# A change to a kernel

A Trainium2 kernel in raw Bass. Each change is traced through the code before it is run; then its result is given, and at the end why.

## The inputs

From the reference program:

~~~python
D_MODEL = 1024
BATCH = 1
SEQ = 256
DEPTH = 2
DEC_BATCH = 8
DEC_SEQ = 8
PAST_LEN = 2048
PAGE_SIZE = 128
N_META = 16
GDN_HEADS = 4
GDN_DK = 128
GDN_DV = 128
GDN_QK_W = GDN_HEADS * GDN_DK
GDN_V_W = GDN_HEADS * GDN_DV
GDN_CONV = 4
GDN_CONV_CH = 2 * GDN_QK_W + GDN_V_W
CHUNK = 64
SC_CH = D_MODEL - GDN_V_W
SC_CONV = 3
D_FF = 2816
NORM_EPS = 1e-6
L2_EPS = 1e-6
OFF_Q = 0
OFF_K = OFF_Q + GDN_QK_W
OFF_V = OFF_K + GDN_QK_W
OFF_Z = OFF_V + GDN_V_W
OFF_BETA = OFF_Z + GDN_V_W
OFF_A = OFF_BETA + GDN_HEADS
OFF_B = OFF_A + GDN_HEADS
OFF_C = OFF_B + SC_CH
OFF_H = OFF_C + SC_CH
PROJ_W = OFF_H + SC_CH
kernel_name = "hymba_gdn_shortconv_macaron_step"
_drawn_inputs = setup_inputs
def setup_inputs(seed: int = 0) -> dict:
    key = jax.random.key(seed)
    ks = jax.random.split(key, 20)
    nrm = jax.random.normal
    dt = jnp.exp(jax.random.uniform(ks[9], (DEPTH, GDN_HEADS), minval=math.log(1e-3), maxval=math.log(1e-1)))
    return {
        "x_prompt": nrm(ks[0], (BATCH, SEQ, D_MODEL), jnp.float32),
        "x_sample": nrm(ks[1], (DEC_BATCH, DEC_SEQ, D_MODEL), jnp.float32),
        "state_gdn": 0.1 * nrm(ks[2], (DEPTH, DEC_BATCH, GDN_HEADS, GDN_DK, GDN_DV), jnp.float32),
        "cache_gdn_conv": nrm(ks[3], (DEPTH, DEC_BATCH, GDN_CONV - 1, GDN_CONV_CH), jnp.float32),
        "cache_sconv": nrm(ks[4], (DEPTH, DEC_BATCH, SC_CONV - 1, SC_CH), jnp.float32),
        "meta_tokens": nrm(ks[5], (N_META, D_MODEL), jnp.float32),
        "w_in": nrm(ks[6], (DEPTH, D_MODEL, PROJ_W), jnp.float32) * D_MODEL ** -0.5,
        "w_out": nrm(ks[7], (DEPTH, D_MODEL, D_MODEL), jnp.float32) * D_MODEL ** -0.5,
        "conv_gdn": nrm(ks[8], (DEPTH, GDN_CONV, GDN_CONV_CH), jnp.float32) * GDN_CONV ** -0.5,
        "conv_sc": nrm(ks[10], (DEPTH, SC_CONV, SC_CH), jnp.float32) * SC_CONV ** -0.5,
        "a_log": jnp.log(jax.random.uniform(ks[11], (DEPTH, GDN_HEADS), minval=1.0, maxval=16.0)),
        "dt_bias": dt + jnp.log(-jnp.expm1(-dt)),
        "gdn_norm": 1.0 + 0.01 * nrm(ks[12], (DEPTH, GDN_DV), jnp.float32),
        "norm_gains": 1.0 + 0.01 * nrm(ks[13], (DEPTH, 6, D_MODEL), jnp.float32),
        "ffn1_gate": nrm(ks[14], (DEPTH, D_MODEL, D_FF), jnp.float32) * D_MODEL ** -0.5,
        "ffn1_up": nrm(ks[15], (DEPTH, D_MODEL, D_FF), jnp.float32) * D_MODEL ** -0.5,
        "ffn1_down": nrm(ks[16], (DEPTH, D_FF, D_MODEL), jnp.float32) * D_FF ** -0.5,
        "ffn2_gate": nrm(ks[17], (DEPTH, D_MODEL, D_FF), jnp.float32) * D_MODEL ** -0.5,
        "ffn2_up": nrm(ks[18], (DEPTH, D_MODEL, D_FF), jnp.float32) * D_MODEL ** -0.5,
        "ffn2_down": nrm(ks[19], (DEPTH, D_FF, D_MODEL), jnp.float32) * D_FF ** -0.5,
    }
def setup_inputs(seed=0):
    import zlib
    import numpy as np
    out = dict(_drawn_inputs(seed))
    spreads = {}
    factors = {}
    for name, (base, spread) in spreads.items():
        noise = np.random.default_rng([zlib.crc32(name.encode()), seed]).standard_normal(out[name].shape)
        drawn = base * np.exp(spread * noise) if base else spread * noise
        out[name] = jnp.asarray(drawn.astype(out[name].dtype))
    for name, factor in factors.items():
        out[name] = (out[name] * factor).astype(out[name].dtype)
    return out
~~~

## The kernel

This version passes the check below. Parts that the changes do not touch are left out, as marked.

~~~python
import itertools
from contextlib import ExitStack
import numpy as np
import concourse.bass as bass
from concourse import mybir
F32 = mybir.dt.float32
F32R = mybir.dt.float32r
ALU = mybir.AluOpType
ACT = mybir.ActivationFunctionType
AXIS = mybir.AxisListType
P = 128
DEPTH = 2
D_MODEL = 1024
KT = D_MODEL // P
HEADS = 4
N_PROMPT, N_META = 256, 16
SEQS, SEQ_T = 8, 8
N_SAMPLE = SEQS * SEQ_T
# ... lines 19 to 21 left out
C_TILE = 2
# ... lines 23 to 33 left out
G_LEN, S_LEN = G_SEQ0 + SEQS * G_STEP, S_SEQ0 + SEQS * S_STEP
N_UP, N_DOWN, N_IN, N_OUT = FT, 2 * KT, 14, 4
# ... lines 36 to 54 left out
SMALL_MASKS = ["pair", "ident", "lv2", "lv4", "lv8", "lv8_meta", "lv16"]
LEVELS = {0: [2, 4, 8, 16, 32, 64], 1: [2, 4, 8, 16, 32, 64], 2: [2, 4, 8]}
ORDER = [2, 0, 1]
PARTS = 3
PART_KT = [(0, 3), (3, 6), (6, KT)]
LAG = 2
PER_SLOT = 2
NO_PRODUCTS = ("unit", "nt", "o_inv", "o_low", "spread", "key_hi", "key_lo", "key_twin", "val_hi", "val_lo", "val_twin", "mirror", "place", "o_scale")
# ... lines 63 to 69 stand in the diff
for n in range(4):
    TILES += [("c", n), ("h", n)]
TILE_OF = {tile: i for i, tile in enumerate(TILES)}
HALVED = {c for c in range(CHUNKS) if not any(at <= c < at + N_DOWN for at in AT_DOWN)}
PIECE = list(itertools.accumulate([2 if c in HALVED else 1 for c in range(CHUNKS)], initial=0))
def end_of_chunk(c):
    if c < AT_IN:
# ... lines 77 to 82 left out
def delta_stages():
    after = {("kst",): [(("vt", C_TILE), LAG)]}
    for n, t in enumerate(ORDER):
# ... lines 86 to 89 left out
        for m in levels:
            after["x", t, m] = [(("nt", t), 1) if m == 2 else (("y", t, m // 2), LAG)]
            if m == SQUARE:
                after["place", t] = [(("mirror", t, m // 2), 1)]
            if m == 2 * SQUARE:
                after["x", t, m].append((("place", t), 1))
                after["yt", t, m] = [(("x", t, m), LAG)]
                continue
            after["y", t, m] = [(("x", t, m), LAG)]
# ... lines 99 to 106 left out
        read = ("ks", t) if n > 0 else ("kst",)
# ... lines 108 to 118 left out
    for half in range(2):
# ... lines 120 to 126 left out
    for k, (h, half) in enumerate(pairs):
# ... lines 128 to 137 left out
def mixer_steps():
# ... lines 139 to 141 left out
    slot_work = [[] for _ in range(end)]
# ... lines 143 to 155 left out
    for i in range(2 * HEADS):
# ... lines 157 to 159 left out
        slot_work[rows_at[i]].append(("sq_sum", i))
        if i + 2 < 2 * HEADS and rows_at[i] >= (conv_at[i + 2] + 2 if i + 2 in conv_at else 0):
            slot_work[rows_at[i]].append(("sq", i + 2))
            sq_at[i + 2] = rows_at[i]
    for i, at in conv_at.items():
        slot_work[at] += [("tap", tile[i]), ("conv", tile[i])]
        slot_work[at + 1].append(("silu", tile[i]))
        if i < 2 * HEADS and sq_at[i] > rows_at[i - 2]:
            slot_work[sq_at[i]].append(("sq", i))
    scores_at = rows_at[2 * HEADS - 1] + 1
    slot_work[scores_at].append(("norms",))
    for n, t in enumerate(ORDER):
        slot_work[scores_at + 2 * n].append(("qk", t))
        slot_work[scores_at + 2 * n + 1].append(("kk", t))
    for i in range(QKV_T + 4, tiles - 1):
        if (i - QKV_T - 8) % 2:
            slot_work[(i + 1 - first) * PARTS] += [("tap", i), ("conv", i)]
    for n in range(4):
        at = (TILE_OF["z", n] + 1 - first) * PARTS
        slot_work[max(at, gates_at + 4)].append(("silu", TILE_OF["z", n]))
    silu_end = conv_at[QKV_T - 1] + 1
    slot_work[silu_end + 1].append(("key_norms",))
    for i in range(first, tiles - 1):
        if i % 2:
            at = (i + 1 - first) * PARTS
            slot_work[at].insert(0, ("hi", i // 2, 0))
# ... lines 186 to 193 stand in the diff
    after = delta_stages()
    followers = {name: [] for name in after}
    for name, before in after.items():
        for other, lag in before:
# ... lines 198 to 204 stand in the diff
        return max([path(other) + max(lag, 1) for other, lag in followers[name]], default=0)
    left = sorted(after, key=lambda name: -path(name))
    at = {}
    def fill(now):
        chosen, products = [], 0
        for name in list(left):
            if products + (name[0] not in NO_PRODUCTS) <= PER_SLOT and now >= earliest.get(name, 0) and \
                    all(other in at and at[other] + lag <= now for other, lag in after[name]):
                chosen.append([name])
# ... lines 214 to 218 left out
    for now in range(end):
        i, p = first + now // PARTS, now % PARTS
        steps.append(("part", i, p))
        if p == PARTS - 1:
            steps.append(("evac", i))
        fillers = fill(now)
        ahead = [work for work in fillers[:1] if work[0][0] not in BEHIND]
        steps += sum(ahead, []) + slot_work[now] + sum(fillers[len(ahead):], [])
    now, tail = end, [("finish",)]
    while left:
        assert now < end + 20
        steps += sum(fill(now), [])
        if tail:
            steps.append(tail.pop())
        now += 1
    steps += tail + [("out_o", 0), ("out_o", 1), ("out_o", 2), ("out", 0), ("out", 1), ("out_o", 3)]
    return steps + [("out", m) for m in range(2, KT)]
# ... lines 236 to 242 stand in the diff
    for step in mixer_steps():
        if step[0] in EVACUATED_BY and step != ("o", C_TILE):
            order.append(step)
            engine = EVACUATED_BY[step[0]]
            left_psum[step] = (engine, n[engine])
            n[engine] += 1
    return order, left_psum, n
class Signal:
    def __init__(self, sem, per_layer=0, by=1):
        self.sem, self.per, self.by = sem, per_layer, by
    def at(self, n, layer=0):
        return (layer * self.per + n + 1) * self.by
class Chain:
    def __init__(self, engine, sem):
        self.engine, self.sem, self.n = engine, sem, 0
    def step(self, ins):
        ins.then_inc(self.sem, 1)
        self.n += 1
        self.engine.wait_ge(self.sem, self.n)
def decoder_trunk(nc, io):
    ctx = ExitStack()
    with ctx:
# ... lines 265 to 273 left out
        def sb(name, shape, dt=F32):
            return place(name, shape, dt, region(size(shape)))
        def stack(at, *specs):
            out = []
            for name, shape, dt in specs:
                out.append(place(name, shape, dt, at))
                at += (size(shape) + 31) // 32 * 32
            return out, at
        X = sb("X", [P, KT, T])
        XH = sb("XH", [P, KT, TP], F32R)
        XL = sb("XL", [P, KT, TP], F32R)
# ... lines 285 to 287 left out
        WH = [sb(f"WH{i}", [P, A_LEN], F32R) for i in range(SLOTS)]
        W8R = sb("W8R", [P, KT * 8])
        W8X = sb("W8X", [P, KT, 4 * HEADS], F32R)
        SEQ_S = sb("SEQ_S", [P, SEQS, HEADS, P])
        PR_S = sb("PR_S", [P, HEADS, P])
        PAR_ALL = sb("PAR_ALL", [P, DEPTH, N_PAR])
        HALF_G = sb("HALF_G", [P, DEPTH, 2, KT])
        EPSC = sb("EPSC", [P, 2])
        HIST_G = sb("HIST_G", [P, DEPTH, QKV_T, SEQS, G_HIST])
        HIST_S = sb("HIST_S", [P, DEPTH, 4, SEQS, S_HIST])
# ... lines 298 to 303 stand in the diff
        sq_at = region(3 * TP * 4)
        (SQX0, SQX1, ACCY), sq_end = stack(sq_at, ("SQX0", [P, TP], F32), ("SQX1", [P, TP], F32), ("ACCY", [P, TP], F32))
        (XM0, XM1), xm_end = stack(sq_at, ("XM0", [P, HEADS, P], F32), ("XM1", [P, HEADS, P], F32))
        SQX = [SQX0, SQX1]
        assert xm_end <= sq_end - (TP - T) * 4
        SQY = [sb(f"SQY{i}", [P, TP]) for i in range(2)]
        ACCX = sb("ACCX", [P, TP])
        TMP = [sb(f"TMP{i}", [P, T]) for i in range(2)]
        RC = sb("RC", [P, 4, TT])
        NEW_G = sb("NEW_G", [P, QKV_T, 1 + SEQS, G_HIST])
        NEW_S = sb("NEW_S", [P, 4, 1 + SEQS, S_HIST])
        TOK = sb("TOK", [P, 16, TT, HEADS])
        B8 = sb("B8", [P, TT, 2 * HEADS])
        NEG_A = sb("NEG_A", [P, DEPTH, HEADS])
        SEQ_EL = sb("SEQ_EL", [P, HEADS, SEQS + 1])
        SEQ_GB = sb("SEQ_GB", [P, HEADS, SEQS + 1])
        SSQ = sb("SSQ", [P, TT, 2 * HEADS])
# ... lines 321 to 324 left out
        (EXT,), at = stack(e_end - size([P, 2 * HEADS, G_LEN]), ("EXT", [P, QKV_T, G_LEN], F32))
        (OH, _, OL), _ = stack(at, ("OH", [P, HEADS, TP], F32R), ("OV", [P, HEADS, TP], F32),
                                  ("OL", [P, HEADS, TP], F32R))
        (QKV, UEXT, ZS, BY, QKM), at = stack(
            at, ("QKV", [P, QKV_T, TP], F32), ("UEXT", [P, 4, S_LEN], F32), ("ZS", [P, HEADS, T], F32),
            ("BY", [P, 4, T], F32), ("QKM", [P, TT, HEADS, P], F32))
# ... lines 331 to 348 left out
        (VS, CV0, CV1, RB2), at = stack(g_at, ("VS", [P, TT, HEADS, P], F32), ("CV0", [P, G_LEN], F32),
                                   ("CV1", [P, G_LEN], F32), ("RB2", [P, T], F32))
# ... lines 351 to 356 left out
        (DA, EGB, KST), at = stack(y_at, ("DA", [P, TT, HEADS, P], F32), ("EGB", [P, HEADS, P], F32),
                                   ("KST", [P, HEADS, P], F32))
# ... lines 359 to 365 left out
        NVP = DA
        PS = ctx.enter_context(nc.psum_tensor("PS", [P, 8, 512], F32))
        GROUP_ORDER, LEFT_PSUM, N_EVAC = delta_groups()
        GROUP_INDEX = {name: n for n, name in enumerate(GROUP_ORDER)}
        def sig(name, per, by=1):
            return Signal(ctx.enter_context(nc.semaphore(name)), per, by)
        def sem(name):
            return ctx.enter_context(nc.semaphore(name))
# ... lines 374 to 377 left out
        y_done = sig("y_done", KT // 2)
        raw_in = [[sig(f"raw_in{i}_{half}", 0, 16) for half in range(2)] for i in range(SLOTS)]
        w8_in, states_in = sig("w8_in", 1, 16), sig("states_in", 1, 16)
        w8_hi, w8_lo = sig("w8_hi", 1), sig("w8_lo", 1)
        split_hi, split_lo = sig("split_hi", PIECE[-1]), sig("split_lo", PIECE[-1])
        products, first_cols = sig("products", PRODUCTS), sig("first_cols", 2)
        x_hi, x_lo, x_sq, x_new = (sig(n, 3 * KT) for n in ("x_hi", "x_lo", "x_sq", "x_new"))
        y_copied, y_sq, y_scaled = (sig(n, 3 * KT) for n in ("y_copied", "y_sq", "y_scaled"))
        x_acc, y_acc = sig("x_acc", 3), sig("y_acc", 3 * (KT - 1))
        x_cols, x_root, x_inv, x_rows, x_rb = (sig(n, 3) for n in ("x_cols", "x_root", "x_inv", "x_rows", "x_rb"))
        y_cols, y_root, y_inv, y_rows = (sig(n, 3) for n in ("y_cols", "y_root", "y_inv", "y_rows"))
        gate_scaled, up_scaled, silu_done, h_full, h_hi, h_lo = (
            sig(n, 2 * FT) for n in ("gate_scaled", "up_scaled", "silu_done", "h_full", "h_hi", "h_lo"))
        hist_set = sig("hist_set", 1)
        proj_read = sig("proj_read", 2 * N_IN)
        tap0, conv_done = sig("tap0", QKV_T + 4), sig("conv_done", QKV_T)
        act_out = sig("act_out", QKV_T + 4)
        qk_sq, sq_summed = sig("qk_sq", 2 * HEADS), sig("sq_summed", 2 * HEADS)
# ... lines 396 to 402 stand in the diff
        to_act, to_dve = sig("to_act", 3 + TT), sig("to_dve", 1 + TT)
        gate_g = sig("gate_g", 1)
        dd_raw, dd_exp = sig("dd_raw", TT), sig("dd_exp", TT)
        pair_set, turned = sig("pair_set", TT), sig("turned", TT)
        mirrored = sig("mirrored", sum(m < SQUARE for levels in LEVELS.values() for m in levels))
        inverse_blank, placed = sig("inverse_blank", 1), sig("placed", C_TILE)
        filled = sig("filled", len(GROUP_ORDER))
        evac = {"dve": sig("evac_dve", N_EVAC["dve"]), "act": sig("evac_act", N_EVAC["act"])}
        kst_zero = sig("kst_zero", 1)
        seq_spread = sig("seq_spread", 2 * HEADS)
        key_hi, key_lo, key_twin = sig("key_hi", 2), sig("key_lo", 2), sig("key_twin", 2)
        val_hi, val_lo, val_twin = sig("val_hi", 2), sig("val_lo", 2), sig("val_twin", 2)
        o_inv, o_full, o_scaled = sig("o_inv", TT), sig("o_full", 1), sig("o_scaled", C_TILE)
        states_out, hist_out = sig("states_out", 2, 16), sig("hist_out", 2, 16)
        out_sem = sem("out_sem")
        chain_dve, chain_act = sem("chain_dve"), sem("chain_act")
        def mask(name, width=P):
            return MK[:, MASKS.index(name), 0:width]
# ... lines 421 to 428 left out
        def bank(i):
            return PS[:, i, :]
        def heads_bank(name):
            return PS[:, 5 + GROUP_INDEX[name] % 3, :].rearrange("p (h n) -> p h n", h=HEADS)
# ... lines 433 to 445 left out
        P16 = PS[:, 4, 0:48].rearrange("p (t c) -> p t c", t=TT)
        CUM = PS[:, 5 + GROUP_INDEX["cum",] % 3, :]
# ... lines 448 to 450 left out
        QK_COLS = PS[:, 4, 48:72].rearrange("p (t c) -> p t c", t=TT)
        O_COLS = PS[:, 4, 72:72 + HEADS]
        Y_COLS, X_COLS = PS[:, 7, 400:400 + TT], PS[:, 6, 400:400 + TT]
        Y_ROWS, X_ROWS = PS[:, 7, 0:TP], PS[:, 6, 0:TP]
        (BETA, G, GC, EG, NEG_EG, KTS, EL, NK, CK, WQ, RO, T0, T1, T2, T3, T4) = (TOK[:, i, :, :] for i in range(16))
        def qT(cols):
            return QKV[:, 0:HEADS, cols]
        def kT(cols):
            return QKV[:, HEADS:2 * HEADS, cols]
        def vT(cols):
            return QKV[:, 2 * HEADS:3 * HEADS, cols]
        def tcols(t):
            return slice(t * P, (t + 1) * P)
# ... lines 464 to 467 left out
            return PAR_ALL[:, layer, at:at + 1]
        def proj_bank(i):
            return i if i < 4 else 7 if i == 4 else (i - 5) % 3
        def up_bank(c, half):
            return 2 * (c % 3) + half
        def down_bank(m):
            return 2 + m % 4
# ... lines 475 to 481 stand in the diff
        def quad(n):
            return slice(n * QUAD, (n + 1) * QUAD)
        KEY_HI, KEY_LO = [(0, 1), (0, 1)], [(2, 3), (2, 3)]
        VAL_HI, VAL_LO = [(0, 2), (1, 3)], [(1, 3), (0, 2)]
        SILUS = [TILES[step[1]] for step in STEPS if step[0] == "silu"]
        program = ctx.enter_context(nc.Block())
        def slot_of(layer, c):
# ... lines 489 to 495 left out
        def piece(c, half):
            return slice(half * A_LEN // 2, (half + 1) * A_LEN // 2) if c in HALVED else slice(0, chunk_length(c))
# ... lines 498 to 502 left out
        def tokens(f):
            return T if f < 2 * DEPTH - 1 else N_PROMPT + N_SAMPLE
        def mixed(layer):
            return T if layer < DEPTH - 1 else N_PROMPT + N_SAMPLE
        def tile_tokens(layer, i):
            return mixed(layer) if TILES[i][0] in ("z", "b") else T
        def silu_of(kind, n, layer):
            return act_out.at(SILUS.index((kind, n)), layer)
# ... lines 511 to 515 left out
        def _(sp):
# ... lines 517 to 524 left out
            def load_half(layer, c, half):
                slot, cols = slot_of(layer, c), piece(c, half)
                sp.dma_start(RAW[slot][:, cols], source(layer, c)[:, cols]).then_inc(raw_in[slot][half].sem, 16)
            def load(layer, c):
                if (layer, c) >= (0, SLOTS):
                    old = ahead(layer, c, -SLOTS) if c >= SLOTS else (layer - 1, c - SLOTS + CHUNKS)
                    if old[1] in LAST_BUT_ONE:
                        sp.wait_ge(first_cols.sem, first_cols.at(LAST_BUT_ONE.index(old[1]), old[0]))
# ... lines 533 to 552 left out
            for layer in range(DEPTH):
                for c in range(CHUNKS):
# ... lines 555 to 567 left out
                    if c == 8:
                        if layer > 0:
                            sp.wait_ge(states_out.sem, states_out.at(1, layer - 1))
                        sp.dma_start(SEQ_S[:, :, :, :], io["states"][layer]).then_inc(states_in.sem, 16)
                    if (layer, c) >= (0, SLOTS):
                        load(layer, c)
            for g in range(KT // 2):
                sp.wait_ge(y_done.sem, y_done.at(g))
                own = slice(2 * g, 2 * g + 2)
                sp.dma_start(io["y"][:, own, :], X[:, own, 0:N_PROMPT + N_SAMPLE]).then_inc(out_sem, 16)
            sp.wait_ge(out_sem, 16 * KT // 2)
        @program.gpsimd
        def _(pool):
# ... lines 581 to 586 left out
            for layer in range(DEPTH):
# ... lines 588 to 597 left out
                pool.memset(KST[:, :, :], 0.0).then_inc(kst_zero.sem, 1)
                if layer > 0:
                    pool.wait_ge(hist_out.sem, hist_out.at(1, layer - 1))
                for step in STEPS:
                    what, t = step[0], step[-1]
                    if what == "evac" and TILES[t][0] == "qkv":
                        n = TILES[t][1]
                        pool.wait_ge(proj_read.sem, proj_read.at(t, layer))
# ... lines 606 to 619 left out
                    elif what == "evac" and TILES[t][0] == "h":
                        n = TILES[t][1]
                        pool.wait_ge(proj_read.sem, proj_read.at(t, layer))
# ... lines 623 to 631 left out
                pool.dma_start(io["state_s"][layer], SEQ_S[:, :, :, :]).then_inc(states_out.sem, 16)
# ... lines 633 to 635 left out
        def _(act):
            ch = Chain(act, chain_act)
            def split_high(layer, c, half):
                if layer == DEPTH:
                    return
                slot, cols = slot_of(layer, c), piece(c, half)
                act.wait_ge(*landed(layer, c, half))
                act.activation(WH[slot][:, cols], RAW[slot][:, cols], ACT.Copy).then_inc(split_hi.sem, 1)
# ... lines 644 to 647 left out
            def x_high(layer, j, m):
# ... lines 649 to 655 left out
                act.activation(XH[:, m, 0:T], X[:, m, :], ACT.Copy, scale=gain(layer, j, 0, m)).then_inc(x_hi.sem, 1)
            def x_square(layer, j, m):
                act.activation(SQ8[:, m, :], X[:, m, :], ACT.Square).then_inc(x_sq.sem, 1)
# ... lines 659 to 678 left out
            def out_tile(layer, j, m, b, n, done, ps, acc_value):
# ... lines 680 to 682 left out
                act.activation(SQY[b][:, 0:n], ps[:, 0:n], ACT.Square).then_inc(y_sq.sem, 1)
                scale = gain(layer, j, 1, m) if (layer, j) == (DEPTH - 1, 2) else 1.0
                act.activation(hidden(Y, m, n), ps[:, 0:n], ACT.Copy, scale=scale).then_inc(y_copied.sem, 1)
# ... lines 686 to 693 left out
            def ffn(layer, s):
                j, n = 2 * s, tokens(2 * layer + s)
                act.preload_act_table(ACT.Silu)
                def up_tile(c, k):
# ... lines 698 to 700 left out
                    act.activation(hidden(HH, c, n), HF[k][:, 0:n], ACT.Copy).then_inc(h_hi.sem, 1)
# ... lines 702 to 716 left out
            def tap0_of(layer, i):
# ... lines 718 to 720 left out
                act.wait_ge(proj_read.sem, proj_read.at(i, layer))
# ... lines 722 to 734 left out
            def silu(layer, i):
                kind, n = TILES[i]
                if kind == "z":
                    act.wait_ge(proj_read.sem, proj_read.at(i, layer))
                    act.activation(ZS[:, n, 0:mixed(layer)], ZS[:, n, 0:mixed(layer)], ACT.Silu).then_inc(act_out.sem, 1)
                elif kind == "qkv":
# ... lines 741 to 744 left out
                    act.activation(seqs(QKV[:, n, N_PROMPT:N_PROMPT + N_SAMPLE]),
                                   seqs(cv[:, G_SEQ0:])[:, :, 0:SEQ_T], ACT.Silu).then_inc(act_out.sem, 1)
            def evacuated(ins):
                ins.then_inc(evac["act"].sem, 1)
            def group(name, layer):
                act.wait_ge(filled.sem, filled.at(GROUP_INDEX[name], layer))
                return heads_bank(name)
# ... lines 752 to 756 left out
            def mixer(layer):
                act.preload_act_table(ACT.Exp)
                for step in STEPS:
# ... lines 760 to 766 left out
                    elif what == "sq":
# ... lines 768 to 770 left out
                        act.activation(SQX[t % 2][:, :], QKV[:, t, :], ACT.Square).then_inc(qk_sq.sem, 1)
# ... lines 772 to 782 left out
                    elif what == "cum":
                        act.wait_ge(filled.sem, filled.at(GROUP_INDEX[step], layer))
# ... lines 785 to 799 left out
                    elif what == "kt":
                        act.wait_ge(evac["act"].sem, evac["act"].at(LEFT_PSUM["cum",][1], layer))
                        if t != C_TILE:
                            act.wait_ge(filled.sem, filled.at(GROUP_INDEX["x", t, LEVELS[t][-1]], layer))
                        scaled_copy(KTL[:, t, :, :], step, layer, KTS[:, t, :])
                    elif what == "place":
                        act.wait_ge(inverse_blank.sem, inverse_blank.at(0, layer))
                        act.wait_ge(mirrored.sem, mirrored.at(NTH["mirror", t, SQUARE // 2], layer))
                        for b in range(2):
                            act.activation(N64[t][block(b), :, block(b)], NB[t][block(b), :, :], ACT.Copy)
                        for b in (3, 2, 1, 0):
                            ins = act.activation(MI[block(b), t, :, block(b)], MB[t][block(b), :, :], ACT.Copy)
                        ins.then_inc(placed.sem, 1)
                    elif what == "key_hi":
                        if t == 0:
                            act.wait_ge(filled.sem, filled.at(GROUP_INDEX["y", C_TILE, LEVELS[C_TILE][-1]], layer))
                        else:
                            act.wait_ge(filled.sem, filled.at(GROUP_INDEX["kst",], layer))
                        act.wait_ge(evac["act"].sem, evac["act"].at(LEFT_PSUM["kt", C_TILE][1], layer))
                        for q in sorted(KEY_HI[t], key=lambda q: q != t):
                            ins = act.activation(KSP[t][quad(q), :, :], KTL[quad(t), C_TILE, :, :], ACT.Copy)
                        ins.then_inc(key_hi.sem, 1)
                    elif what == "key_twin":
                        act.wait_ge(key_lo.sem, key_lo.at(NTH["key_lo", t], layer))
                        one, two = KEY_LO[t]
                        act.activation(KSP[t][quad(two), :, :], KSP[t][quad(one), :, :].bitcast(F32),
                                       ACT.Copy).then_inc(key_twin.sem, 1)
                    elif what == "val_hi":
                        act.wait_ge(evac["dve"].sem, evac["dve"].at(LEFT_PSUM["nv", C_TILE][1], layer))
                        for q in VAL_HI[t]:
                            ins = act.activation(VSP[t][quad(q), :, :], NVP[quad(t), C_TILE, :, :], ACT.Copy)
                        ins.then_inc(val_hi.sem, 1)
                    elif what == "val_twin":
                        act.wait_ge(val_lo.sem, val_lo.at(NTH["val_lo", t], layer))
# ... lines 834 to 847 stand in the diff
                    elif what == "o_cols":
                        act.wait_ge(to_act.sem, to_act.at(3 + NTH[step], layer))
                        act.activation(T1[:, t, :], T0[:, t, :], ACT.Sqrt).then_inc(to_dve.sem, 1)
                    elif what == "o_scale":
                        act.wait_ge(o_inv.sem, o_inv.at(NTH["o_inv", t], layer))
                        own = kT(tcols(t))
                        for h in range(HEADS):
                            ins = act.activation(own[:, h, :], own[:, h, :], ACT.Copy, scale=RO[:, t, h:h + 1])
                        ins.then_inc(o_scaled.sem, 1)
                    elif what == "rob":
# ... lines 858 to 861 left out
                        cols = slice(t * P, min((t + 1) * P, mixed(layer)))
                        act.activation(OH[:, :, cols], kT(cols), ACT.Copy).then_inc(o_hi.sem, 1)
                    elif what == "finish":
# ... lines 865 to 868 left out
                        act.activation(XH[:, HEADS:KT - 1, 0:n], BY[:, 0:3, 0:n], ACT.Copy).then_inc(mix_hi.sem, 1)
                        act.wait_ge(mix_y.sem, mix_y.at(3, layer))
                        act.activation(XH[:, KT - 1, 0:n], BY[:, 3, 0:n], ACT.Copy).then_inc(mix_hi.sem, 1)
                    elif what == "out":
# ... lines 873 to 875 left out
                        out_tile(layer, 1, m, m % 2, mixed(layer), products.at(PR_OUT + m, layer), PS[:, OUT_BANK[m % 4], :],
# ... lines 877 to 898 left out
            for layer in range(DEPTH):
# ... lines 900 to 903 left out
                act.activation(W8X[:, :, 0:2 * HEADS], W8R[:, :].rearrange("p (k c) -> p k c", k=KT),
                               ACT.Copy).then_inc(w8_hi.sem, 1)
# ... lines 906 to 912 left out
        def _(dve):
            ch = Chain(dve, chain_dve)
            def split_low(layer, c, half):
                if layer == DEPTH:
                    return
                slot, cols = slot_of(layer, c), piece(c, half)
# ... lines 919 to 929 left out
            def x_sum(layer, j):
# ... lines 931 to 933 left out
                dve.tensor_tensor(ACCX[:, 0:T], SQ8[:, 0, :], SQ8[:, 1, :], ALU.add).then_inc(x_acc.sem, 1)
# ... lines 935 to 951 left out
            def boundary(layer, j):
# ... lines 953 to 964 left out
                def add(m):
                    dve.wait_ge(y_scaled.sem, y_scaled.at(j * KT + m, layer))
                    dve.tensor_tensor(X[:, m, 0:n], X[:, m, 0:n], TMP[m % 2][:, 0:n], ALU.add).then_inc(x_new.sem, 1)
                if nxt[0] == DEPTH:
                    for g in range(KT // 2):
                        own = slice(2 * g, 2 * g + 2)
# ... lines 971 to 973 left out
                        dve.tensor_tensor(X[:, own, 0:n], X[:, own, 0:n], Y[:, own, 0:n], ALU.add).then_inc(y_done.sem, 1)
# ... lines 975 to 1000 left out
            def ffn(layer, s):
                j, n = 2 * s, tokens(2 * layer + s)
                def up_tile(c, k):
                    dve.wait_ge(products.sem, products.at(PR_UP[s] + c, layer))
                    dve.tensor_tensor(GR[k][:, 0:n], PS[:, up_bank(c, 0), 0:n], RB[:, 0:n], ALU.mult).then_inc(gate_scaled.sem, 1)
                    dve.tensor_tensor(UR[k][:, 0:n], PS[:, up_bank(c, 1), 0:n], RB[:, 0:n], ALU.mult).then_inc(up_scaled.sem, 1)
# ... lines 1007 to 1055 left out
            def projected(layer, i):
                kind, n = TILES[i]
                ps, own = PS[:, proj_bank(i), :], tile_tokens(layer, i)
# ... lines 1059 to 1068 left out
                else:
                    dve.wait_ge(proj_read.sem, proj_read.at(i - 1, layer))
                    ins = spread(UEXT[:, n, :], S_HIST, S_SEQ0, S_STEP, ps, TMP[n % 2])
                ins.then_inc(proj_read.sem, 1)
            def group(name, layer):
                dve.wait_ge(filled.sem, filled.at(GROUP_INDEX[name], layer))
                return heads_bank(name)
            def evacuated(ins):
                ins.then_inc(evac["dve"].sem, 1)
            def own(name, layer):
                dve.wait_ge(evac["dve"].sem, evac["dve"].at(LEFT_PSUM[name][1], layer))
            def act_group(name, layer):
                dve.wait_ge(evac["act"].sem, evac["act"].at(LEFT_PSUM[name][1], layer))
            def mixer(layer):
                for step in STEPS:
# ... lines 1084 to 1090 left out
                    elif what == "gate_read":
                        dve.wait_ge(filled.sem, filled.at(GROUP_INDEX["gate_rows",], layer))
# ... lines 1093 to 1114 left out
                    elif what == "cum":
                        dve.wait_ge(filled.sem, filled.at(GROUP_INDEX[step], layer))
# ... lines 1117 to 1134 left out
                    elif what == "qk":
                        group(step, layer)
                        act_group(("gb", t), layer)
                        dve.tensor_tensor(qT(tcols(t)), qT(tcols(t)), QKM[:, t, :, :], ALU.mult).then_inc(q_decayed.sem, 1)
                        dve.wait_ge(q_decayed.sem, q_decayed.at(NTH[step], layer))
# ... lines 1140 to 1203 left out
                    elif what == "st":
# ... lines 1205 to 1209 left out
                        else:
                            for h in range(HEADS):
                                ins = dve.scalar_tensor_tensor(PR_S[:, h, :], PR_S[:, h, :], EL[:, t, h:h + 1], st[:, h, :],
                                                               ALU.mult, ALU.add)
                        evacuated(ins)
# ... lines 1215 to 1218 left out
                    elif what == "val_lo":
                        dve.wait_ge(val_hi.sem, val_hi.at(NTH["val_hi", t], layer))
                        dve.tensor_tensor(VSP[t][quad(VAL_LO[t][0]), :, :], NVP[quad(t), C_TILE, :, :],
                                          VSP[t][quad(t), :, :].bitcast(F32), ALU.subtract).then_inc(val_lo.sem, 1)
                    elif what == "spread":
# ... lines 1224 to 1228 left out
                        if NTH[step] == 0:
                            dve.wait_ge(seq_out.sem, seq_out.at(0, layer))
                        if NTH[step] >= 2:
                            dve.wait_ge(filled.sem, filled.at(GROUP_INDEX[SEQ_NAMES[NTH[step] - 2]], layer))
                        dve.tensor_tensor(buf[:, :, :], per_seq, which, ALU.mult).then_inc(seq_spread.sem, 1)
                    elif what == "sn":
                        _, h, half = step
                        sn = group(step, layer)
                        for q in range(4):
                            s = 4 * half + q
# ... lines 1239 to 1244 stand in the diff
                            sums = O_COLS
                        else:
                            act_group(("o", t), layer)
                            sums = T2[:, t, :]
                            ch.step(dve.reduce_sum(sums, vT(tcols(t)), AXIS.X))
                        dve.scalar_tensor_tensor(T0[:, t, :], sums, 1.0 / P, WQ[:, t, :],
                                                 ALU.mult, ALU.add).then_inc(to_act.sem, 1)
# ... lines 1252 to 1254 left out
                    elif what == "rob":
                        cols = slice(t * P, min((t + 1) * P, mixed(layer)))
                        n = cols.stop - cols.start
                        rob = group(step, layer)
                        if t != C_TILE:
                            dve.wait_ge(act_out.sem, silu_of("z", HEADS - 1, layer))
                            evacuated(dve.scalar_tensor_tensor(kT(cols), rob, PAR_ALL[:, layer, C_GN:C_GN + 1], ZS[:, :, cols],
                                                               ALU.mult, ALU.mult))
                            continue
                        dve.wait_ge(seq_copied.sem, seq_copied.at(0, layer))
                        ins = dve.scalar_tensor_tensor(kT(cols), kT(cols), PAR_ALL[:, layer, C_GN:C_GN + 1], rob[:, :, 0:n],
                                                       ALU.mult, ALU.mult)
                        evacuated(ins)
                        own(step, layer)
                        dve.wait_ge(act_out.sem, silu_of("z", HEADS - 1, layer))
                        dve.tensor_tensor(kT(cols), kT(cols), ZS[:, :, cols], ALU.mult).then_inc(o_full.sem, 1)
                    elif what == "o_low":
                        cols = slice(t * P, min((t + 1) * P, mixed(layer)))
# ... lines 1273 to 1325 left out
        def _(pe):
# ... lines 1327 to 1337 left out
            def rows(col, out):
# ... lines 1339 to 1346 left out
            def x_rows_out(layer, j):
                pe.wait_ge(x_inv.sem, x_inv.at(j, layer))
                rows(RC[:, 3, :], X_ROWS).then_inc(x_rows.sem, 1)
# ... lines 1350 to 1437 left out
            def out_norm(layer, j):
# ... lines 1439 to 1450 left out
                rows(RC[:, 1, :], Y_ROWS).then_inc(y_rows.sem, 1)
                if not last:
                    keep_busy(7)
            def evacuated(name, layer):
                engine, count = LEFT_PSUM[name]
                pe.wait_ge(evac[engine].sem, evac[engine].at(count, layer))
            def bank_free(name, layer):
                index = GROUP_INDEX[name]
                if index >= 3:
                    evacuated(GROUP_ORDER[index - 3], layer)
                if index == 2:
                    pe.wait_ge(proj_read.sem, proj_read.at(4, layer))
            def per_head_products(name, layer, lhsT, rhs, transpose=False):
                bank_free(name, layer)
                out = heads_bank(name)
                for h in range(HEADS):
                    if transpose:
                        ins = pe.transpose(out[:, h, :], lhsT(h), mask("ident"))
                    else:
                        ins = pe.matmul(out[:, h, :], lhsT(h), rhs(h), start=True, stop=True)
                ins.then_inc(filled.sem, 1)
            def seq_scores(step, layer, rhs):
# ... lines 1473 to 1477 left out
                ins.then_inc(filled.sem, 1)
# ... lines 1479 to 1483 left out
            def mixer(layer):
# ... lines 1485 to 1488 left out
                for step in STEPS:
# ... lines 1490 to 1492 left out
                    elif what == "part":
# ... lines 1494 to 1496 left out
                        if part == 0:
                            if i > 4:
                                pe.wait_ge(proj_read.sem, proj_read.at(i - 5 if i < 8 else i - 3, layer))
# ... lines 1500 to 1512 left out
                    elif what == "gate_rows":
# ... lines 1514 to 1526 left out
                        ins.then_inc(filled.sem, 1)
# ... lines 1528 to 1532 left out
                    elif what == "cum":
# ... lines 1534 to 1540 left out
                        ins.then_inc(filled.sem, 1)
# ... lines 1542 to 1558 left out
                    elif what == "x":
# ... lines 1560 to 1579 left out
                        ins.then_inc(filled.sem, 1)
                    elif what == "y":
                        _, t, m = step
                        evacuated(("x", t, m), layer)
                        if m > 2:
                            mirror_made(t, m // 2)
                        bank_free(step, layer)
                        out = heads_bank(step)
                        for h in range(HEADS):
                            if m == SQUARE:
# ... lines 1590 to 1593 left out
                            else:
                                for b in range(P // SQUARE):
                                    ins = pe.matmul(out[block(b), h, 0:SQUARE // 2], MB[t][block(b), h, :],
                                                    XB[t][block(b), h, 0:SQUARE // 2], start=True, stop=True)
                        ins.then_inc(filled.sem, 1)
                    elif what == "yt":
                        _, t, m = step
                        evacuated(("x", t, m), layer)
                        bank_free(step, layer)
                        for h in range(HEADS):
                            ins = pe.matmul(heads_bank(step)[0:m, h, 0:m], XB[t][m:P, h, 0:m], MI[m:P, t, h, m:P],
                                            start=True, stop=True)
# ... lines 1606 to 1638 stand in the diff
                        per_head_products(step, layer, lambda h: kT(tcols(t))[:, h, :], lambda h: PR_S[:, h, :])
                    elif what == "nv":
                        evacuated(("kst",) if t == C_TILE else ("ks", t), layer)
                        if t == C_TILE:
                            mirror_made(t, LEVELS[t][-1])
                            bank_free(step, layer)
                            for h in range(HEADS):
                                for b in range(P // SQUARE):
                                    ins = pe.matmul(heads_bank(step)[block(b), h, :], MB[t][block(b), h, :], VS[block(b), t, h, :],
                                                    start=True, stop=True)
                            ins.then_inc(filled.sem, 1)
                        else:
                            evacuated(("yt", t, LEVELS[t][-1]), layer)
                            per_head_products(step, layer, lambda h: MI[:, t, h, :], lambda h: VS[:, t, h, :])
                    elif what == "st":
                        evacuated(("nv", t), layer)
                        evacuated(("kt", t), layer)
                        part = slice(META_AT, META_AT + N_META) if t == C_TILE else slice(0, P)
                        per_head_products(step, layer, lambda h: KTL[part, t, h, :], lambda h: NVP[part, t, h, :])
                    elif what == "o" and t != C_TILE:
                        evacuated(("nv", t), layer)
                        pe.wait_ge(q_decayed.sem, q_decayed.at(ORDER.index(t), layer))
                        evacuated(("qk", t), layer)
                        bank_free(step, layer)
                        out = heads_bank(step)
                        for h in range(HEADS):
                            pe.matmul(out[:, h, :], QKM[:, t, h, :], NVP[:, t, h, :], start=True, stop=False)
                            ins = pe.matmul(out[:, h, :], qT(tcols(t))[:, h, :], PR_S[:, h, :], start=False, stop=True)
                        ins.then_inc(filled.sem, 1)
                    elif what == "sn":
# ... lines 1669 to 1672 left out
                        pe.matmul(heads_bank(step), KSP[half][:, h, :], SEQ_BUF[NTH[step] % 2][:, :, :],
                                  start=True, stop=True).then_inc(filled.sem, 1)
                    elif what == "o_cols" and t == C_TILE:
                        pe.wait_ge(seq_copied.sem, seq_copied.at(0, layer))
# ... lines 1677 to 1687 left out
                    elif what == "out_o":
# ... lines 1689 to 1692 left out
                        if m < 3:
                            pe.wait_ge(proj_read.sem, proj_read.at(2 * N_IN - 3 + m, layer))
                        else:
                            pe.wait_ge(seq_copied.sem, seq_copied.at(0, layer))
# ... lines 1697 to 1722 left out
def constants():
    at = np.arange(P)
# ... lines 1725 to 1742 left out
    for n, name in enumerate(SMALL_MASKS):
# ... lines 1744 to 1746 left out
        cols = j if width == SQUARE else j // m * 2 * m + j % m
# ... lines 1748 to 1808 left out
~~~

## The check

Each version is built for the chip and then run in the instruction-level simulator with its race detector on. The run must end, and the outputs must be finite and agree with the reference within bounds. A version can fail by a data race, a semaphore race, a deadlock, NaN or inf, wrong values, a read of memory that it has not written, or a refusal by the build. The simulator fills memory that was never written with NaN and refuses most reads of bytes that still belong to an earlier tile.

## Change 1, to the kernel above

~~~diff
--- before.py
+++ after.py
@@ -63,7 +63,6 @@
 SQUARE = 32
 BEHIND = ("rob", "o_inv", "o_low", "o_scale")
 QUAD = 32
-READS = 2 * HEADS
 READ_AT, OUT_AT = 35, 49
 TILES = [("qkv", n) for n in range(6)] + [("z", 0), ("qkv", 6), ("qkv", 7), ("z", 1), ("qkv", 8), ("z", 2), ("qkv", 9), ("z", 3),
                                          ("qkv", 10), ("qkv", 11)] + [("b", n) for n in range(4)]
@@ -186,8 +185,9 @@
             slot_work[at + 1].insert(0, ("hi", i // 2, 1))
             slot_work[at + 1].append(("lo", i // 2, 0))
             slot_work[at + 2].append(("lo", i // 2, 1))
-    for n in range(READS):
-        slot_work[READ_AT + n].append(("read", n))
+    slot_work[READ_AT - 2].append(("gather",))
+    slot_work[READ_AT] += [("rd", 0), ("rd", 1), ("rdt", 0)]
+    slot_work[READ_AT + 2].append(("rdt", 1))
     slot_work[OUT_AT].append(("oC",))
     slot_work[end - 3].append(("hi", N_IN - 1, 0))
     slot_work[end - 2] += [("lo", N_IN - 1, 0), ("hi", N_IN - 1, 1)]
@@ -198,7 +198,7 @@
             followers[other].append((name, lag))
     earliest = {("vt", t): silu_end + 3 for t in ORDER}
     earliest.update({("unit", t): scores_at + 2 * n + 2 for n, t in enumerate(ORDER)})
-    earliest["kst",] = READ_AT + READS - 1 + LAG
+    earliest["kst",] = READ_AT + 5 + LAG
     earliest["o", C_TILE] = OUT_AT + 1
     latest = {("nv", C_TILE): OUT_AT - LAG}
     def path(name):
@@ -236,7 +236,7 @@
 EVACUATED_BY = {
     "gate_rows": "dve", "cum": "act", "gb": "act", "qk": "dve", "kk": "dve", "vt": "act", "x": "dve", "y": "dve",
     "yt": "dve", "kt": "act", "kst": "dve", "nv": "dve", "ks": "dve", "o": "act", "st": "dve", "rob": "dve",
-    "sn": "dve",
+    "sn": "dve", "rd": "act", "rdt": "act",
 }
 def delta_groups():
     order, left_psum, n = [], {}, {"dve": 0, "act": 0}
@@ -298,6 +298,8 @@
         GATE_P = sb("GATE_P", [P, DEPTH, 2, HEADS])
         MK = sb("MK", [P, len(MASKS), P])
         SMK = sb("SMK", [P, len(SMALL_MASKS), SQUARE])
+        RDS = sb("RDS", [P, HEADS, P])
+        QS = sb("QS", [P, HEADS, N_SAMPLE])
         IND = sb("IND", [P, SEQS + 1])
         IND4 = sb("IND4", [P, SEQS // 2])
         RB = sb("RB", [P, T])
@@ -396,7 +398,7 @@
         mix_y, mix_hi, mix_lo = sig("mix_y", 4), sig("mix_hi", 2), sig("mix_lo", 2)
         o_hi, o_lo = sig("o_hi", TT), sig("o_lo", TT)
         q_decayed = sig("q_decayed", TT)
-        seq_read, seq_keys, seq_out = sig("seq_read", 1), sig("seq_keys", 1), sig("seq_out", 1)
+        gathered, seq_out, seq_added = sig("gathered", 1), sig("seq_out", 1), sig("seq_added", 1)
         new_hist, qk_hist = sig("new_hist", 2), sig("qk_hist", 1)
         key_norm, seq_copied = sig("key_norm", 1), sig("seq_copied", 1)
         small = sig("small", 2)
@@ -475,7 +477,6 @@
         STEPS = mixer_steps()
         SEQ_G = SEQ_GB[:, :, :]
         SEQ_READ = PS[:, 3, :].rearrange("p (h n) -> p h n", h=HEADS)
-        READ_QK = PS[:, 3, :].rearrange("p (h two n) -> p h two n", h=HEADS, two=2)
         NTH = {step: sum(other[0] == step[0] for other in STEPS[:n]) for n, step in enumerate(STEPS)}
         SEQ_NAMES = [name for name in GROUP_ORDER if name[0] == "sn"]
         SEQ_BUF = [SB0, SB1]
@@ -834,14 +835,33 @@
                         one, two = VAL_LO[t]
                         act.activation(VSP[t][quad(two), :, :], VSP[t][quad(one), :, :].bitcast(F32),
                                        ACT.Copy).then_inc(val_twin.sem, 1)
-                    elif what == "read" and t == READS - 1:
-                        act.wait_ge(seq_read.sem, seq_read.at(0, layer))
-                        act.wait_ge(kst_zero.sem, kst_zero.at(0, layer))
-                        act.activation(KST[:, :, 0:N_SAMPLE], READ_QK[:, :, 1, :], ACT.Copy).then_inc(seq_keys.sem, 1)
+                    elif what == "gather":
+                        act.wait_ge(q_decayed.sem, q_decayed.at(ORDER.index(C_TILE), layer))
+                        by_seq = RDS[:, :, :].rearrange("p h (s n) -> p h s n", s=SEQS)
+                        sample = slice(N_PROMPT, N_PROMPT + N_SAMPLE)
+                        for n, rows in enumerate((qT(sample), kT(sample))):
+                            ins = act.activation(by_seq[:, :, :, n * SEQ_T:(n + 1) * SEQ_T],
+                                                 rows.rearrange("p h (s n) -> p h s n", s=SEQS), ACT.Copy)
+                        ins.then_inc(gathered.sem, 1)
+                    elif what == "rd":
+                        rows = group(step, layer)
+                        if t == 0:
+                            act.wait_ge(filled.sem, filled.at(GROUP_INDEX["rd", 1], layer))
+                        else:
+                            act.wait_ge(filled.sem, filled.at(GROUP_INDEX["rdt", 0], layer))
+                        evacuated(act.activation(RDS[:, :, :], rows, ACT.Copy))
+                    elif what == "rdt":
+                        by_seq = group(step, layer).rearrange("p h (c n) -> p h c n", n=SQUARE)
+                        own = slice(t * N_SAMPLE // 2, (t + 1) * N_SAMPLE // 2)
+                        if t == 0:
+                            act.wait_ge(kst_zero.sem, kst_zero.at(0, layer))
+                        act.activation(KST[:, :, own].rearrange("p h (c n) -> p h c n", n=SEQ_T), by_seq[:, :, :, SEQ_T:2 * SEQ_T],
+                                       ACT.Copy)
+                        evacuated(act.activation(QS[:, :, own].rearrange("p h (c n) -> p h c n", n=SEQ_T),
+                                                 by_seq[:, :, :, 0:SEQ_T], ACT.Copy))
                     elif what == "o" and t == C_TILE:
-                        act.wait_ge(seq_out.sem, seq_out.at(0, layer))
-                        act.activation(kT(tcols(t)), SEQ_READ, ACT.Copy)
-                        act.activation(vT(tcols(t)), SEQ_READ, ACT.Square).then_inc(seq_copied.sem, 1)
+                        act.wait_ge(seq_added.sem, seq_added.at(0, layer))
+                        act.activation(vT(tcols(t)), kT(tcols(t)), ACT.Square).then_inc(seq_copied.sem, 1)
                     elif what == "o":
                         act.activation(kT(tcols(t)), group(step, layer), ACT.Copy)
                         evacuated(act.activation(vT(tcols(t)), heads_bank(step), ACT.Square))
@@ -1239,6 +1259,12 @@
                             ins = dve.scalar_tensor_tensor(SEQ_S[:, s, h, :], SEQ_S[:, s, h, :], SEQ_EL[:, h, s:s + 1],
                                                            sn[:, q, :], ALU.mult, ALU.add)
                         evacuated(ins)
+                    elif what == "o" and t == C_TILE:
+                        dve.wait_ge(seq_out.sem, seq_out.at(0, layer))
+                        act_group(("rdt", 1), layer)
+                        sample = kT(tcols(t))[:, :, 0:N_SAMPLE]
+                        dve.tensor_copy(kT(tcols(t))[:, :, N_SAMPLE:], SEQ_READ[:, :, N_SAMPLE:])
+                        dve.tensor_tensor(sample, SEQ_READ[:, :, 0:N_SAMPLE], QS[:, :, :], ALU.add).then_inc(seq_added.sem, 1)
                     elif what == "o_cols":
                         if t == C_TILE:
                             dve.wait_ge(small.sem, small.at(1, layer))
@@ -1606,33 +1632,30 @@
                         ins.then_inc(filled.sem, 1)
                     elif what == "kt":
                         per_head_products(step, layer, lambda h: kT(tcols(t))[:, h, :], None, transpose=True)
-                    elif what == "read":
-                        h, half = t // 2, t % 2
+                    elif what == "rd":
                         if t == 0:
                             pe.wait_ge(states_in.sem, states_in.at(0, layer))
-                            pe.wait_ge(proj_read.sem, proj_read.at(3, layer))
-                            pe.wait_ge(q_decayed.sem, q_decayed.at(ORDER.index(C_TILE), layer))
-                        for s in range(half * SEQS // 2, (half + 1) * SEQS // 2):
-                            own = slice(s * SEQ_T, (s + 1) * SEQ_T)
-                            cols = slice(N_PROMPT + s * SEQ_T, N_PROMPT + (s + 1) * SEQ_T)
-                            ins = pe.matmul(READ_QK[:, h, :, own], SEQ_S[:, s, h, :], QKV[:, h:2 * HEADS:HEADS, cols],
-                                            start=(h == 0 and s == 0), stop=(h == HEADS - 1 and s == SEQS - 1))
-                        if t == READS - 1:
-                            ins.then_inc(seq_read.sem, 1)
+                            pe.wait_ge(gathered.sem, gathered.at(0, layer))
+                        bank_free(step, layer)
+                        for h in range(HEADS):
+                            for c in range(SEQS // 2):
+                                n = t * SEQS // 2 + c
+                                ins = pe.matmul(heads_bank(step)[c * SQUARE:c * SQUARE + 2 * SEQ_T, h, :],
+                                                RDS[:, h, n * 2 * SEQ_T:(n + 1) * 2 * SEQ_T], SEQ_S[:, n, h, :], start=True, stop=True)
+                        ins.then_inc(filled.sem, 1)
+                    elif what == "rdt":
+                        evacuated(("rd", t), layer)
+                        per_head_products(step, layer, lambda h: RDS[:, h, :], None, transpose=True)
                     elif what == "oC":
                         t = C_TILE
-                        pe.wait_ge(seq_keys.sem, seq_keys.at(0, layer))
+                        pe.wait_ge(proj_read.sem, proj_read.at(3, layer))
                         evacuated(("nv", t), layer)
                         evacuated(("qk", t), layer)
                         for h in range(HEADS):
-                            pe.matmul(SEQ_READ[:, h, 0:N_SAMPLE], NVP[:, t, h, :], QKM[:, t, h, 0:N_SAMPLE],
-                                      start=False, stop=True, skip_group_check=True)
-                        for h in range(HEADS):
-                            ins = pe.matmul(SEQ_READ[:, h, N_SAMPLE:], NVP[:, t, h, :], QKM[:, t, h, N_SAMPLE:],
-                                            start=True, stop=True)
+                            ins = pe.matmul(SEQ_READ[:, h, :], NVP[:, t, h, :], QKM[:, t, h, :], start=True, stop=True)
                         ins.then_inc(seq_out.sem, 1)
                     elif what == "kst":
-                        pe.wait_ge(seq_keys.sem, seq_keys.at(0, layer))
+                        evacuated(("rdt", 1), layer)
                         per_head_products(step, layer, lambda h: KST[:, h, :], None, transpose=True)
                     elif what == "ks":
                         evacuated(("st", ORDER[ORDER.index(t) - 1]), layer)
~~~

### Trace

1. The diff, hunk by hunk.
- `READS` goes.
- Slots: `gather` at 33; `rd 0`, `rd 1`, `rdt 0` at 35; `rdt 1` at 37.
- `earliest["kst",]` changes formula.
- `rd` and `rdt` become delta groups evacuated by act, so they rotate through banks 5 to 7 and count on `filled` and `evac["act"]`.
- New SBUF tensors `RDS` [128,4,128] and `QS` [128,4,64].
- Signals `gathered`, `seq_added` replace `seq_read`, `seq_keys`.
- `READ_QK` goes.
- ScalarE: new `gather`, `rd`, `rdt`; `o` of `C_TILE` only squares `kT`.
- VectorE: new `o` of `C_TILE` writes `kT` from bank 3 and `QS`.
- TensorE: `rd` matmuls, `rdt` transposes, `oC` as fresh groups in bank 3, `kst` waits on `rdt 1`.

2. Earliest slot of `kst`: before 35 + 8 - 1 + 2 = 44, now 35 + 5 + 2 = 42, after slot 37. `LEFT_PSUM["rdt", 1]` is thus earlier in the order.

3. Space: `RDS` takes 4·128·4 = 2048 bytes a partition, `QS` 1024. The total cannot be formed, since `region` is left out.

4. Is `q_decayed` met before `gather`? It is incremented at `qk` of tile 2, slot `scores_at`; the lines fixing `scores_at` are left out. The old `read 0` waited on it at slot 35, the new wait stands at 33, so a `scores_at` of 34 would hang. The printed lines do not decide this.

5. Layout. `gather` writes `RDS[:, h, s*16 + 0..7]` = q and `s*16 + 8..15` = k: both sides [128,4,8,8], all 128 columns written, ScalarE SBUF to SBUF. `rd` with t = 0, h = 0: c = 0 writes partitions 0..15 from columns 0..15 and `SEQ_S[:, 0, 0, :]`; c = 3 writes 96..111. With t = 1, c = 3: n = 7, columns 112..127. Output starts 0, 32, 64, 96 are the column-tile positions that the Trainium skill ("TensorE: Matmul & The Clock Gate") allows. Each matmul is its own group, so a later `start=True` clears bits and leaves data. After the copy and transpose, column c·32 + j holds the q read for j < 8 and the k read for 8 ≤ j < 16. `KST[:, :, t*32 + c*8 + j]` gets sequence 4t + c, the order of the old `own` slices. The values match.

6. Is everything that the `rd` evacuation reads written? `act.activation(RDS[:, :, :], rows, ACT.Copy)` reads all 128 partitions by 512 columns. The `rd` matmuls write 0..15, 32..47, 64..79, 96..111 only. Partitions 16..31 and the like hold earlier contents of the same tensor `PS`. Earlier groups rotate through banks 5, 6, 7, and `per_head_products` (used by `kt`, `nv`, `ks`) writes `out[:, h, :]` whole; the `gb`, `qk`, `kk` bodies are left out, but their three tiles each come before slot 35 if step 4 holds. The stale rows become columns 16..31 of each block after the transpose, and the copies take only `0:SEQ_T` and `SEQ_T:2 * SEQ_T`. A non-finite stale value would stay in its own column only if the transpose is pure movement; stale scores are expected finite. No failure follows from the printed lines.

7. Bank rotation and deadlock. Let `rd 0` have index g; `rd 1` is g+1, `rdt 0` is g+2, adjacent in slot 35. TensorE: `rd 0` waits `gathered` and evacuation g-3; `rd 1` waits g-2; `rdt 0` waits evacuation of `rd 0` and g-1. ScalarE: `rd 0` waits `filled` g and g+1; `rd 1` waits g+1 and g+2; `rdt 0` waits g+2. The chain runs PE g, PE g+1, ACT g, PE g+2, ACT g+1, ACT g+2. Evacuations g-3..g-1 stand earlier in `STEPS`. Group g+3 waits on ACT g, g+4 on ACT g+1, all reachable. There is no cycle.

8. `RDS` hazards. The overwrite by `rd 0` follows both matmul sets through `filled` g+1. The overwrite by `rd 1` follows the `rdt 0` transposes through `filled` g+2. `rdt 1` reads after `evacuated(("rd", 1))`. The `gather` write precedes these through `gathered` and `filled`. The next layer's `gather` follows ScalarE's wait on `filled` of `rdt 1`. These close.

9. `KST` and `QS`. `rdt 0` waits `kst_zero`. The `KST` copy has no increment; the `QS` copy behind it carries `evac`. The Trainium skill ("PSUM — Partial Sum Buffer") states that ScalarE's queue is strict FIFO and that an increment on an engine instruction fires at its completion; the two copies run on one datapath in that order. `kst` waits on evacuation `rdt 1`, whose count includes `rdt 0`. VectorE reads `QS` after `act_group(("rdt", 1), layer)`. `KST` lies in a stacked region at `y_at`; the first write keeps the old guard, `kst_zero`.

10. Waits that went with the removed blocks. `proj_read.at(3)` moves to `oC`, now the first writer of bank 3 (later `proj_bank` values are 7 and 0..2). For the reads TensorE no longer waits `q_decayed` directly, but gets it through `gathered`. `seq_keys` guarded bank 3 against the key copy, which no longer reads it. `SEQ_S` reads by `rd` precede the `sn` updates, since `sn` waits `filled` of later TensorE groups. `spread` still waits `seq_out`, still incremented once.

11. New VectorE writes to `kT(tcols(2))`. Earlier readers: `kt`, `qk`, `kk` of tile 2 on TensorE and `sq` and `gather` on ScalarE. `sq` and `gather` are ordered by `act_group`. Is `kt` of tile 2 before `oC` in TensorE order? The old ScalarE write had the same single guard `seq_out`, whose increment sits on the last `oC` matmul, and matmuls complete in program order; the placement of `kt` is in left-out lines and depends on `after`, which the diff leaves alone. `tensor_tensor` has one PSUM input and one SBUF input from partition 0, both [128,4,64]: legal.

12. The `tensor_copy` carries no increment; the `tensor_tensor` behind it writes disjoint columns and increments `seq_added`. ScalarE squares the whole `kT` tile after that wait, which is a cross-engine wait on the later instruction of a FIFO queue. `seq_copied` follows `seq_added`, so `rob`, `o_cols` and `out_o` with m = 3 still see `kT` written and bank 3 read. Only VectorE reads bank 3 now, which leaves no collision. `("o", C_TILE)` stays out of the groups, and its VectorE branch uses no `evacuated`. An earlier branch catching `o` on VectorE could only be in left-out lines; `EVACUATED_BY` gives `o` to act.

13. ScalarE's write of `vT(tcols(2))` follows `seq_added`, hence `seq_out`, hence `nv`, `vt` of tile 2. Counts `filled` and `N_EVAC` are derived from `STEPS` and grow by four consistently.

14. No certain fault was found. Open points, by rank: stale partitions in step 6, the unseen `scores_at` in step 4, the extra 3072 bytes. The riskiest new access on the ordering side is the overwrite of `RDS` while TensorE uses it, closed by `act.wait_ge(filled.sem, filled.at(GROUP_INDEX["rd", 1], layer))` and its `rdt 0` twin. The version is expected to pass.

Verdict before the run: it passes the check (chance of passing: 66 in 100).

### Result

The version passed the check.

## Why change 1 passed

A near version failed with a data race:

~~~text
PsumBankConflict: PSUM bank conflict (core 0): DVE READ(PS) and the earlier Activation READ(PS) both use PSUM bank 3, partitions 0-31, and nothing orders them: the earlier instruction is Activation instruction #308 and engine DVE is only synchronized with Activation instructions through #307.
Prior Instruction I-1445 : ACT Activation wait:S[seq_out]>=1 out=[dt.float32@QKV_106_set+1856:[[4608, 128], [384, 4], [1, 64]]] in=[dt.float32@PS_set+1600:[[4096, 128], [128, 4], [1, 64]], 0, 1, 0] func=ActivationFunctionType.Copy  update:S[chain_act]++1
[cut]
~~~

From that version to this one:

~~~diff
--- before.py
+++ after.py
@@ -861,6 +861,4 @@
                                                  by_seq[:, :, :, 0:SEQ_T], ACT.Copy))
                     elif what == "o" and t == C_TILE:
-                        act.wait_ge(seq_out.sem, seq_out.at(0, layer))
-                        ch.step(act.activation(kT(tcols(t))[:, :, N_SAMPLE:], SEQ_READ[:, :, N_SAMPLE:], ACT.Copy))
                         act.wait_ge(seq_added.sem, seq_added.at(0, layer))
                         act.activation(vT(tcols(t)), kT(tcols(t)), ACT.Square).then_inc(seq_copied.sem, 1)
@@ -1266,4 +1264,5 @@
                         act_group(("rdt", 1), layer)
                         sample = kT(tcols(t))[:, :, 0:N_SAMPLE]
+                        dve.tensor_copy(kT(tcols(t))[:, :, N_SAMPLE:], SEQ_READ[:, :, N_SAMPLE:])
                         dve.tensor_tensor(sample, SEQ_READ[:, :, 0:N_SAMPLE], QS[:, :, :], ALU.add).then_inc(seq_added.sem, 1)
                     elif what == "o_cols":
~~~

The exposed place is the readout of the `oC` result in bank 3. The rule comes from the Trainium skill ("PSUM — Partial Sum Buffer"): two engines must not access one bank and quadrant at once, read against read and at disjoint columns included. The message applies the same rule.

In the near version ScalarE copied `SEQ_READ[:, :, N_SAMPLE:]` after its own wait on `seq_out`. That is I-1445, whose offset 1600 is 3·512 + 64. VectorE was released by the same `seq_out` and read bank 3, likely in the `tensor_tensor` on `SEQ_READ[:, :, 0:N_SAMPLE]`. Its wait on ScalarE, `act_group(("rdt", 1), layer)`, covers only earlier work, and the message has it synchronized through #307 while the copy is #308. The increment of `chain_act` is awaited by ScalarE alone.

This version moves that half to `dve.tensor_copy(kT(tcols(t))[:, :, N_SAMPLE:], SEQ_READ[:, :, N_SAMPLE:])`, so one engine does both reads. ScalarE now squares `kT` from SBUF after `act.wait_ge(seq_added.sem, seq_added.at(0, layer))`, and `seq_added` sits on the later of the two VectorE instructions. The kernel before the change was safe because ScalarE did both reads of `SEQ_READ`, the Copy and the Square. A run on a chip: not run.

The trace in hindsight. One inference in step 6 does not hold: step 4 bounds only `scores_at`, the slot of `qk` of tile 2, while the last `kk` stands at `scores_at + 5`, so it does not follow that all three tiles come before slot 35. Step 12 decided it, by finding one engine reading the `oC` result; its "Only VectorE reads bank 3" holds for that result, while `OUT_BANK` is left out. Step 14 ranked the `RDS` overwrite riskiest on the ordering side, whereas the near version broke at bank 3. Step 4's "would hang" was a guess on left-out lines. Steps 3 and 6 rested on left-out lines; steps 9 and 11 leaned on the old guards `kst_zero` and `seq_out`. The pass settles the space for 3072 more bytes and, for the simulator only, the wait on `q_decayed` at slot 33 and the read of partitions that `rd` does not write.

To carry over. When a change reassigns the evacuation of a PSUM result between ScalarE and VectorE, list every reader of that bank and quadrant. Disjoint columns and a shared wait on the producer do not order two engines, so either one engine reads it all or one waits on the other's read.
